# A change to a kernel

A Trainium2 kernel in Tile for eight cores. Each change is traced through the code before it is run; then its result is given, and at the end why.

## The inputs

From the reference program:

~~~python
D_MODEL = 1024
BATCH = 1
SEQ = 1024
DEPTH = 1
N_MLSTM_HEADS = 4
MLSTM_WIDTH = D_MODEL // 2
V_HEAD_DIM = MLSTM_WIDTH // N_MLSTM_HEADS
QK_HEAD_DIM = V_HEAD_DIM // 2
QK_WIDTH = N_MLSTM_HEADS * QK_HEAD_DIM
N_GATES = 4 * N_MLSTM_HEADS
CHUNK = 128
N_FOURIER_GROUPS = 4
FOURIER_WIDTH = D_MODEL - MLSTM_WIDTH
FOURIER_GROUP_DIM = FOURIER_WIDTH // N_FOURIER_GROUPS
MIX_WIDTH = MLSTM_WIDTH + FOURIER_WIDTH
IN_SPLITS = [QK_WIDTH, QK_WIDTH, MLSTM_WIDTH, MLSTM_WIDTH, FOURIER_WIDTH, N_GATES]
IN_COLS = sum(IN_SPLITS)
D_FF = 4 * D_MODEL
N_MOD = 6
ALPHA = (2 * DEPTH) ** 0.25
BETA = (8 * DEPTH) ** -0.25
LN_EPS = 1e-5
kernel_name = "hybrid_mlstm_fnet_deepnorm_adaln_block"
_first_inputs = setup_float32
_narrow_inputs = setup_float32
~~~

The reference program's inputs, by name, type and shape, before any split over the cores:

~~~text
x: bfloat16 [1, 1024, 1024]
c: bfloat16 [1, 1024]
w_ada: bfloat16 [1, 1024, 6144]
b_ada: bfloat16 [1, 6144]
w_in: bfloat16 [1, 1024, 2064]
b_gate: bfloat16 [1, 16]
mlstm_norm_w: bfloat16 [1, 512]
w_out: bfloat16 [1, 1024, 1024]
ln1_g: bfloat16 [1, 1024]
ln1_b: bfloat16 [1, 1024]
w_ff1: bfloat16 [1, 1024, 4096]
b_ff1: bfloat16 [1, 4096]
w_ff2: bfloat16 [1, 4096, 1024]
b_ff2: bfloat16 [1, 1024]
ln2_g: bfloat16 [1, 1024]
ln2_b: bfloat16 [1, 1024]
~~~

## The kernel

This version passes the check below. Parts that the changes do not touch are left out, as marked.

~~~python
import numpy as np
import ml_dtypes
import concourse.bass as bass
import concourse.tile as tile
from concourse import mybir
from concourse.libnrt import PhysicalAddress, get_dma_mask_from_physical, logical_to_physical_core_id
from concourse.kernels.custom_comms.operand import DstId, remote_transfer
F32 = mybir.dt.float32
BF = mybir.dt.bfloat16
ALU = mybir.AluOpType
ACT = mybir.ActivationFunctionType
AX = mybir.AxisListType
ALPHA = 2 ** 0.25
EPS = 1e-5
GROUP = [list(range(8))]
SHARE = {"fo": "P", "fq": "Sw", "rr": "wps", "x1p": "wp", "yy": "wp", "rx": "ln1_t", "h2": "xn", "x1": "qS", "tF": "ab", "pmf": "ab", "pmb": "wv", "tf": "ax"}
def input_shard_spec():
    all8 = ("core_a", "core_b", "hbm")
    return {
        "x": (None, all8, None),
        "w_ff1": (None, None, "hbm"),
        "b_ff1": (None, "hbm"),
        "w_ff2": (None, "hbm", None),
    }
# ... lines 25 to 37 left out
def _peer(phys):
    return phys ^ 1
def _send(cc, arm, dst_phys, src, dst, sem):
    pa = PhysicalAddress.from_phys(dst_phys)
    mask = get_dma_mask_from_physical(arm.pa.phys, dst_phys)
    cc.remote_dma_fused([remote_transfer(
        dst_ids=[DstId(rid=pa.rid, pnc=pa.pnc)], dma_engine_mask=mask,
        remote_sem=sem.sem, src=src, dst=dst)])
    return bin(mask).count("1")
def _swap(tc, cc, src, dst, sem):
    n = 0
    for arm in tc.SwitchCoreId([mybir.EngineType.Pool], n=256):
        n = _send(cc, arm, _peer(arm.pa.phys), src, dst, sem)
    trig = cc.last_trigger
    cc.wait_inc(sem, n, acquire=[dst])
    return trig
def _join(tc, cc, pairs, sem):
    n = 0
    for arm in tc.SwitchCoreId([mybir.EngineType.Pool], n=256):
        h = arm.logical % 2
        n = 0
        for src, dst in pairs:
            for phys in (_peer(arm.pa.phys), arm.pa.phys):
                n += _send(cc, arm, phys, src, dst(h), sem)
    cc.wait_inc(sem, n, acquire=[dst(h) for _, dst in pairs for h in (0, 1)])
def kernel(tc, ins, outs):
    nc = tc.nc
    V, S, G, T = nc.vector, nc.scalar, nc.gpsimd, nc.tensor
# ... lines 66 to 69 left out
    out = outs[0][0]
    pid = nc.sync.partition_id()
    head = pid // 2
    headv = nc.vector.partition_id() // 2
# ... lines 74 to 89 left out
    def after(later, earlier):
        tc.add_manual_dep(later.ins, earlier.ins.name, mybir.DependencyInfo(
            mybir.DependencyClass.Sync, mybir.DependencyReason.DATA), reason="order")
    with tc.tile_pool(name="sb", bufs=1) as sb, \
            tc.tile_pool(name="ps", bufs=8, space=bass.MemoryType.PSUM) as pp, \
            tc.manual_schedule(engines={mybir.EngineType.PE, mybir.EngineType.DVE, mybir.EngineType.Activation}):
        def bank(shape=(128, 512), dt=F32):
            return pp.tile(list(shape), dt, name="bank", tag="b")
        def st(shape, dt, name):
            return sb.tile(list(shape), dt, name=name, tag=SHARE.get(name, name))
# ... lines 100 to 103 left out
        wo = st([128, 8, 512], BF, "wo")
        wout = st([128, 8, 1024], BF, "wout")
        w1t = st([128, 8, 2048], BF, "w1t")
        w2t = st([128, 16, 1024], BF, "w2t")
# ... lines 108 to 117 left out
        epst = st([128, 1], F32, "epst")
        V.memset(epst[:], EPS)
        one1 = st([1, 128], BF, "one1")
        V.memset(one1[:], 1.0)
# ... lines 122 to 124 left out
        nc.scalar.dma_start(out=cvec[:], in_=c[0].rearrange("(p k) -> p k", k=8))
        nc.sync.dma_start(out=xs[:], in_=x)
        win_k = w_in.rearrange("(k p) n -> p k n", p=128)
        w16 = st([128, 8, 16], BF, "w16")
# ... lines 129 to 138 left out
        wsrc = w_ada.rearrange("(p k) n -> p k n", k=8)
        nc.sync.dma_start(out=wadaA[:], in_=wsrc[:, :, bass.ds(pid * 256, 256)])
        nc.gpsimd.dma_start(out=bg16[:], in_=ins["b_gate"][:, :].broadcast_to([128, 16]))
        nc.sync.dma_start(out=w16[:], in_=win_k[:, :, 2048:2064])
        wp = st([128, 8, 256], BF, "wp")
        wps = st([128, 8, 256], BF, "wps")
        nc.sync.dma_start(out=wp[:, :, 0:64], in_=win_k[:, :, bass.ds(pid * 64 + 512, 64)])
        nc.sync.dma_start(out=wp[:, :, 64:128], in_=win_k[:, :, bass.ds(pid * 64 + 1536, 64)])
        nc.sync.dma_start(out=wp[:, :, 128:192], in_=win_k[:, :, bass.ds(head * 64, 64)])
        nc.sync.dma_start(out=wp[:, :, 192:256], in_=win_k[:, :, bass.ds(head * 64 + 256, 64)])
        nc.sync.dma_start(out=badaG[:], in_=b_ada[:, bass.ds(pid * 128 + 2048, 128)])
        nc.sync.dma_start(out=badaB[:], in_=b_ada[:, bass.ds(pid * 384 + 3072, 384)])
        dft = w2t[:, 12:16, :].rearrange("p a (b c) -> p a b c", c=512)
        vaug = st([128, 8, 65], BF, "vaug")
# ... lines 153 to 169 left out
        G.tensor_copy(out=selE[64:128, :, 64:128], in_=idt[64:128, 392:400].unsqueeze(2).broadcast_to([64, 8, 64]))
        def warm(n):
            wb = bank()
            for _ in range(n):
                T.matmul(wb[:], lhsT=wz[:, 0:128], rhs=wz[:], start=True, stop=True)
        def ln_stats(src, name):
            stt = st([128, 2, 6], F32, name + "_st")
            mv = st([128, 2], F32, name + "_mv")
            rs = st([128, 1], F32, name + "_rs")
            V.bn_stats(out=stt[:, 0], in_=src[:, 0:512])
            V.bn_stats(out=stt[:, 1], in_=src[:, 512:1024])
            V.bn_aggr(out=mv[:], in_=stt[:])
            S.activation(out=rs[:], in_=mv[:, 1:2], func=ACT.Ln, bias=epst[:])
            S.activation(out=rs[:], in_=rs[:], func=ACT.Exp, scale=-0.5)
            return mv, rs
        ce = st([128, 8], F32, "ce")
        S.activation(out=ce[:], in_=cvec[:], func=ACT.Exp, scale=-1.0)
        mv, rs = ln_stats(xs, "lnx")
        V.tensor_scalar(out=ce[:], in0=ce[:], scalar1=1.0, scalar2=None, op0=ALU.add)
        V.reciprocal(out=ce[:], in_=ce[:])
        cact = st([128, 8], BF, "cact")
        V.tensor_tensor(out=cact[:], in0=ce[:], in1=cvec[:], op=ALU.mult)
        xn = st([128, 1024], BF, "xn")
        V.tensor_scalar(out=xn[:], in0=xs[:], scalar1=mv[:, 0:1], scalar2=rs[:], op0=ALU.subtract, op1=ALU.mult)
        def gemv(w, b, n, pm, ms):
            for m in ms:
                for k in range(8):
                    T.matmul(pm[:, m:m + 1], lhsT=w[:, k, m * 128:(m + 1) * 128], rhs=cact[:, k:k + 1], start=(k == 0), stop=False)
                T.matmul(pm[:, m:m + 1], lhsT=b[0:1, m * 128:(m + 1) * 128], rhs=one1[:, 0:1], start=False, stop=True)
        hown = st([128, 8, 128], BF, "hown")
        warm(2)
        cf = st([128, 5, 128], F32, "cf")
        V.tensor_copy(out=cf[:, 0:3], in_=idt[:, 0:384].rearrange("p (a b) -> p a b", a=3))
        bigm = st([128, 2, 128], BF, "bigm")
        V.tensor_scalar(out=bigm[:], in0=cf[:, 1:3], scalar1=-30000.0, scalar2=30000.0, op0=ALU.mult, op1=ALU.add)
# ... lines 205 to 218 left out
        V.tensor_copy(out=cf[:, 4], in_=idt[:, 127::-1])
        idf, triF, triB, ones, flip = [cf[:, i, :] for i in range(5)]
        negm = st([64, 16], F32, "negm")
        V.tensor_copy(out=negm[:], in_=idt[0:64, 400:416])
# ... lines 223 to 225 left out
        def mask(d):
            Mb = bank((128, 4, 128))
            T.matmul(Mb[:], lhsT=idb, rhs=bigm[:, d, :].unsqueeze(1).broadcast_to([128, 4, 128]), start=True, stop=False, skip_group_check=True)
            return Mb
        masks = {(0, 0): mask(0), (1, 1): mask(1)}
        warm(3)
        hall = [w1t[:, i, :].rearrange("p (b c) -> p b c", c=256) for i in range(4)]
        gall = st([128, 8, 16], F32, "gall")
# ... lines 234 to 236 left out
        def scale_wp(k):
            V.tensor_scalar(out=wps[:, k], in0=wp[:, k], scalar1=sc1[:, k:k + 1], scalar2=None, op0=ALU.mult)
        with tc.collective(replica_groups=GROUP, shared_outs=[h_[:] for h_ in hall] + [modA[:], gall[:]], sems=6) as cc:
            def send_h(i):
                return cc.remote_dma_broadcast_einops(hall[i][:], hown[:, 2 * i:2 * i + 2].rearrange("p k s -> p (k s)"), remote_sem=cc.sems[2 + i], repeat="R p f -> S p R f")
# ... lines 242 to 277 left out
        for d_ in (
                nc.sync.dma_start(out=wadaG[:], in_=wsrc[:, :, bass.ds(pid * 128 + 2048, 128)]),
                nc.sync.dma_start(out=wo[:, 0:4], in_=win_k[:, 0:4, 1024:1536])):
            after(d_, trig_g)
        wos = w_out.rearrange("(k p) n -> p k n", p=128)
        for k in range(8):
            G.tensor_scalar(out=hmo[:, k], in0=hown[:, k], scalar1=sc1[:, k:k + 1], scalar2=mA[:, k:k + 1], op0=ALU.mult, op1=ALU.add)
        vz = [bank((128, 4, 128)), bank((128, 4, 128))]
        qk = bank()
        def proj(k, what="qv"):
            hv = hall[k // 2][:].rearrange("p r (k s) -> p r k s", k=2)
            if "q" in what:
                T.matmul(qk[:], lhsT=wps[:, k, 128:256], rhs=hv[:, bass.ds(halfp * 4, 4), k % 2, :], start=(k == 0), stop=(k == 7))
            if "v" in what:
                for b in range(8):
                    T.matmul(vz[b // 4][:, b % 4, :], lhsT=hv[:, b, k % 2, :], rhs=wps[:, k, 0:128], start=(k == 0 and b % 4 == 0), stop=(k == 7), skip_group_check=True)
# ... lines 294 to 296 left out
        V.tensor_copy(out=gates[:].rearrange("p d g (c o) -> p c (d g) o", o=1),
                      in_=gall[:].rearrange("p c (g h) -> p c g h", h=4)[:, :, :, bass.ds(headv, 1)])
# ... lines 299 to 301 left out
        V.scalar_tensor_tensor(out=af[:], in0=fgate, scalar=-1.0, in1=fgate, op0=ALU.mult, op1=ALU.max)
        S.activation(out=af[:], in_=af[:], func=ACT.Exp, scale=-1.0)
        S.activation(out=af[:], in_=af[:], func=ACT.Ln, bias=1.0)
        lf = st([128, 2, 8], F32, "lf")
        V.scalar_tensor_tensor(out=lf[:], in0=fgate, scalar=0.0, in1=af[:], op0=ALU.min, op1=ALU.subtract)
        onesv = cf[:, 3, 0:7]
        V.tensor_tensor_scan(out=px[:, 0, 1:8], data0=onesv, data1=lf[:, 0, 0:7], initial=0.0, op0=ALU.mult, op1=ALU.add)
        V.tensor_tensor_scan(out=px[:, 1, 6::-1], data0=onesv, data1=lf[:, 1, 7:0:-1], initial=0.0, op0=ALU.mult, op1=ALU.add)
# ... lines 310 to 315 left out
        V.tensor_copy(out=Fs[:], in_=Fp[:])
        a4 = a2[:, 0:144].rearrange("p (d x) -> p d x", x=72)[:, :, 0:64].rearrange("p d (b e) -> p d b e", e=32)[:, :, :, 0:8]
        V.tensor_tensor(out=a4, in0=igate.unsqueeze(2).broadcast_to([128, 2, 2, 8]), in1=Fs[:].unsqueeze(2).broadcast_to([128, 2, 2, 8]), op=ALU.subtract)
# ... lines 319 to 325 left out
        ko = st([64, 512], BF, "ko")
        S.activation(out=ko[:], in_=qk[64:128, :], func=ACT.Identity, bias=bqk[64:128, 0:1])
        S.activation(out=qo[:], in_=qk[0:64, :], func=ACT.Identity, bias=bqk[0:64, 1:2], scale=0.125)
        Ml = st([64, 128], F32, "Ml")
        V.tensor_tensor_scan(out=Ml[:], data0=At[:], data1=zer[:], initial=0.0, op0=ALU.max, op1=ALU.max)
        dg = st([16, 16], F32, "dg")
        V.tensor_scalar(out=dg[:], in0=idf[0:16, 0:16], scalar1=Ml[0:16, 127:128], scalar2=None, op0=ALU.mult)
        Xp = bank((64, 16))
        T.matmul(Xp[:], lhsT=ones[0:16, 0:64], rhs=dg[:], start=True, stop=True)
        V.tensor_tensor(out=xm[:, 0:16], in0=Xp[:], in1=negm[:], op=ALU.add)
        pmx = st([64, 1], F32, "pmx")
        V.tensor_reduce(out=pmx[:], in_=xm[:], axis=AX.X, op=ALU.max)
        dgp = st([16, 16], F32, "dgp")
        V.tensor_scalar(out=dgp[:], in0=idf[0:16, 0:16], scalar1=pmx[0:16], scalar2=None, op0=ALU.mult)
        Md = st([64, 128], F32, "Md")
        DD = st([128, 128], BF, "DD")
        V.tensor_scalar(out=Md[:], in0=Ml[:], scalar1=pmx[:], scalar2=pmx[:], op0=ALU.max, op1=ALU.subtract)
        V.tensor_copy(out=DD[0:64], in_=Md[:])
        V.tensor_tensor(out=DD[32:64], in0=Md[32:64], in1=DD[32:64], op=ALU.subtract)
        V.tensor_copy(out=DD[64:128], in_=DD[0:64, ::-1])
# ... lines 346 to 350 left out
        V.tensor_tensor(out=exb[:], in0=a4[:, :, 0, :], in1=pmb[:].rearrange("p (d c) -> p d c", d=2), op=ALU.subtract)
# ... lines 352 to 358 left out
        S.copy(out=Atc[:], in_=At[:])
        nA = st([64, 128], F32, "nA")
        LA = st([128, 128], BF, "LA")
        qev = S.activation(out=nA[:], in_=Atc[:], func=ACT.Identity, bias=pmx[:], scale=-1.0)
        S.activation(out=LA[0:64], in_=Atc[:], func=ACT.Identity, bias=pmx[:], scale=-1.0)
        for d_ in (
                nc.sync.dma_start(out=dft[:], in_=d_t[:, :].rearrange("p (a b c) -> p a b c", a=4, b=2)),
                nc.sync.dma_start(out=cdw[:], in_=d_cd[:, :].rearrange("p (a b c) -> p a b c", a=2, b=2)),
                nc.sync.dma_start(out=wo[:, 4:8], in_=win_k[:, 4:8, 1024:1536])):
            after(d_, qev)
        V.tensor_scalar(out=Mx[0:32], in0=Ml[0:32], scalar1=pmx[0:32], scalar2=None, op0=ALU.max)
        dg2 = st([16, 2, 16], F32, "dg2")
        V.tensor_scalar(out=dg2[:, 0], in0=idf[0:16, 0:16], scalar1=Mx[0:16, 127:128], scalar2=None, op0=ALU.mult)
        V.tensor_scalar(out=dg2[:, 1], in0=idf[0:16, 0:16], scalar1=Md[0:16, 127:128], scalar2=-1.0, op0=ALU.mult, op1=ALU.mult)
        V.tensor_copy(out=Mx[64:96], in_=Mx[0:32, ::-1])
        P = st([128, 2, 8, 128], BF, "P")
        eS = st([128, 1024], BF, "eS")
        qS = st([128, 1024], BF, "qS")
        def build_P(hf, d, full=False):
            Mb = masks.pop((hf, d)) if (hf, d) in masks else mask(d)
            if full:
                T.matmul(Mb[:], lhsT=LA[:], rhs=selE[:, 4 * hf:4 * hf + 4, 64 * d:64 * d + 1].broadcast_to([128, 4, 128]), start=False, stop=False, skip_group_check=True)
            for q in range(4):
                T.matmul(Mb[:, q, :], lhsT=selE[:, 4 * hf + q, 64 * d:64 * d + 1].broadcast_to([128, 128]), rhs=DD[:], start=False, stop=(q == 3), skip_group_check=True)
            if full:
                S.activation(out=P[:, d, 4 * hf:4 * hf + 4], in_=Mb[:], func=ACT.Exp, scale=-1.0)
            else:
                for q in range(4):
                    S.activation(out=P[:, d, 4 * hf + q], in_=Mb[:, q], func=ACT.Exp, scale=-1.0, bias=exb[:, d, 4 * hf + q:4 * hf + q + 1])
        def build_eS(hf):
            eb = bank((128, 4, 128))
            for q in range(4):
                T.matmul(eb[:, q, :], lhsT=selE[:, 4 * hf + q, :], rhs=DD[:], start=True, stop=True)
            S.activation(out=eS[:, 512 * hf:512 * hf + 512], in_=eb[:].rearrange("p a b -> p (a b)"), func=ACT.Exp, scale=-1.0)
        proj(6, "v")
        build_P(0, 0)
        V.tensor_tensor(out=LA[32:64], in0=nA[32:64], in1=LA[32:64], op=ALU.subtract)
        V.tensor_copy(out=LA[64:128], in_=LA[0:64, ::-1])
# ... lines 397 to 401 left out
        V.tensor_tensor(out=ex[:, 0].rearrange("p (d c) -> p d c", d=2), in0=a4[:, :, 0, :], in1=xp[:, 0, :].rearrange("p (d c) -> p d c", d=2), op=ALU.subtract)
        V.tensor_copy(out=ex[:, 1], in_=xp[:, 1])
        V.scalar_tensor_tensor(out=ex[:, 2], in0=Fs[:].rearrange("p d c -> p (d c)"), scalar=-1.0, in1=xp[:, 2], op0=ALU.mult, op1=ALU.subtract)
        S.activation(out=ex[:], in_=ex[:], func=ACT.Exp)
# ... lines 406 to 412 left out
        for g in range(2):
            S.copy(out=zs[:, 4 * g:4 * g + 4], in_=vz[g][:, :, 64:128])
        dec = st([128, 7], F32, "dec")
        flv = exs[:, 2].rearrange("p d c -> p c d")
        G.tensor_tensor(out=zp[:, 0], in0=zs[:, 0:4], in1=zs[:, 4:8], op=ALU.add)
        G.tensor_tensor(out=zp[:, 1], in0=zs[:, 0:4], in1=zs[:, 4:8], op=ALU.subtract)
        ax = st([128, 1024], F32, "ax")
        with tc.collective(replica_groups=GROUP, shared_outs=[abr[:], hr[:], modG[:]], sems=3) as cc:
            kp = bank((128, 8, 64), BF)
            for ch in range(8):
                T.transpose(kp[:, ch, :], kT[:, ch * 128:(ch + 1) * 128], idb[0:64, 0:64])
            ks = st([128, 8, 64], BF, "ks")
            V.tensor_copy(out=ks[:], in_=kp[:])
            wv = st([128, 8, 2, 65], BF, "wv")
            for d in range(2):
                V.tensor_tensor(out=wv[:, :, d, :], in0=vaug[:], in1=exs[:, 0, d, :].unsqueeze(2).broadcast_to([128, 8, 65]), op=ALU.mult)
            V.tensor_copy(out=dec[0:64, 1:7], in_=exs[0:64, 1, 0, 1:7])
            V.tensor_copy(out=dec[64:128, 1:7], in_=exs[64:128, 1, 1, 6:0:-1])
            Ssb = st([128, 8, 128], BF, "Ssb")
            for hf in range(2):
                sp = bank((128, 4, 128))
                for q in range(4):
                    cs = slice((4 * hf + q) * 128, (4 * hf + q) * 128 + 128)
                    T.matmul(sp[:, q, :], lhsT=kT[:, cs], rhs=qT[0:64, cs], start=True, stop=True)
                S.copy(out=Ssb[:, 4 * hf:4 * hf + 4], in_=sp[:])
            build_eS(0)
            build_eS(1)
            pmg = bank((128, 1))
            gemv(wadaG, badaG, 1, pmg, (0,))
            modg = st([128, 1], F32, "modg")
            V.tensor_copy(out=modg[:], in_=pmg[:])
            i3 = cc.remote_dma_broadcast_einops(modG[:], modg[:], remote_sem=cc.sems[2], repeat="R p f -> S p (R f)")
            masks[0, 1] = mask(1)
            kv = bank((128, 7, 65))
            for i in range(7):
                T.matmul(kv[0:64, i, :], lhsT=ks[:, i, :], rhs=wv[:, i, 0, :], start=True, stop=True)
                T.matmul(kv[64:128, i, :], lhsT=ks[:, 7 - i, :], rhs=wv[:, 7 - i, 1, :], start=True, stop=True)
            bz = bank((64, 1))
            for k in range(8):
                T.matmul(bz[:], lhsT=wp[:, k, 64:128], rhs=shb[:, k:k + 1], start=(k == 0), stop=(k == 7))
            S.mul(out=bqk[0:64, 2:3], in_=bz[:], mul=32.0)
            build_P(0, 1)
            eo = [bank(), bank()]
            Es, Os = eo[0][0:64], eo[1][64:128]
            for k in range(4):
                for i, o in enumerate((Es, Os)):
                    T.matmul(o, lhsT=zp[:, i, k, :], rhs=dft[:, k, i, :], start=(k == 0), stop=(k == 3))
            def v4(ap):
                return ap.rearrange("p (r t) -> p r t", t=64)
            build_P(1, 0, True)
            modb = st([128, 16], BF, "modb")
            cc.wait_inc(cc.sems[2], i3, acquire=[modG[:]])
            S.copy(out=modb[:, 0:8], in_=modG[:])
            S.copy(out=ab[:, 0:4, 0, 0, :], in_=v4(Es[:, 0:256]))
            S.copy(out=ab[:, 4:8, 0, 0, :], in_=v4(Es[:, 256:0:-1]))
            S.copy(out=ab[:, 0, 1, 0, 1:64], in_=Es[:, 257:320])
            S.copy(out=ab[:, 1:4, 1, 0, :], in_=v4(Es[:, 320:512]))
            S.mul(out=ab[:, 4, 1, 0, 1:64], in_=Es[:, 511:448:-1], mul=-1.0)
            S.mul(out=ab[:, 5:8, 1, 0, :], in_=v4(Es[:, 448:256:-1]), mul=-1.0)
            C = st([128, 7, 65], F32, "C")
            Cb = st([128, 7, 65], BF, "Cb")
            Sw = st([128, 2, 8, 128], BF, "Sw")
            g1b = st([128, 1024], BF, "g1b")
            g2b = st([128, 1024], BF, "g2b")
            def mod_row(n0):
                gbs = []
                for hf in range(2):
                    gb = bank((128, 4, 128))
                    for q in range(4):
                        n = n0 + 4 * hf + q
                        T.matmul(gb[:, q, :], lhsT=modb[:, n:n + 1].broadcast_to([128, 128]), rhs=idb, start=True, stop=True)
                    gbs.append(gb)
                return gbs
            def mod_out(dst, gbs):
                for hf, gb in enumerate(gbs):
                    S.activation(out=dst[:, 512 * hf:512 * hf + 512], in_=gb[:].rearrange("p a b -> p (a b)"), func=ACT.Identity, bias=1.0)
            def weigh(hf, d, eng):
                return eng.tensor_tensor(out=Sw[:, d, 4 * hf:4 * hf + 4], in0=Ssb[:, 4 * hf:4 * hf + 4], in1=P[:, d, 4 * hf:4 * hf + 4], op=ALU.mult)
            weigh(0, 1, G)
            weigh(0, 0, V)
            c0 = V.tensor_copy(out=C[:, 0], in_=kv[:, 0])
            for d_ in (
                    nc.sync.dma_start(out=wout[:, 4:8], in_=wos[:, 4:8]),
                    nc.sync.dma_start(out=wout[:, 0:2], in_=wos[:, 0:2])):
                after(d_, c0)
            for i in range(1, 7):
                V.scalar_tensor_tensor(out=C[:, i], in0=C[:, i - 1], scalar=dec[:, i:i + 1], in1=kv[:, i], op0=ALU.mult, op1=ALU.add)
                if i == 3:
                    V.tensor_tensor(out=qS[:], in0=qT[:], in1=eS[:], op=ALU.mult)
                    V.tensor_copy(out=Cb[:, 0:4], in_=C[:, 0:4])
                    weigh(1, 1, V)
            V.tensor_copy(out=Cb[:, 4:7], in_=C[:, 4:7])
            w10 = weigh(1, 0, V)
            after(G.tensor_scalar(out=ax[:], in0=xs[:], scalar1=ALPHA, scalar2=None, op0=ALU.mult), w10)
            V.tensor_copy(out=ab[:, 0:4, 0, 1, :], in_=v4(Os[:, 0:256]))
            V.tensor_copy(out=ab[:, 4:8, 0, 1, :], in_=v4(Os[:, 255::-1]))
            S.copy(out=ab[:, 0:4, 1, 1, :], in_=v4(Os[:, 256:512]))
            S.activation(out=ab[:, 0, 0, 0, 0:1], in_=Es[:, 0:1], func=ACT.Identity, bias=bqk[0:64, 2:3])
            ab_done = S.mul(out=ab[:, 4:8, 1, 1, :], in_=v4(Os[:, 511:255:-1]), mul=-1.0)
            def gate_o(op_, ks_):
                for k in ks_:
                    T.matmul(op_[:], lhsT=hmo[:, k, :], rhs=wo[:, k, :], start=(k == 0), stop=(k == 7))
            hd = st([128, 8, 2, 64], BF, "hd")
            hs_ = st([128, 8, 64], BF, "hs_")
            den = st([128, 8, 2], F32, "den")
            def num(pairs):
                nb = [bank((128, 4, 65)) for _ in pairs]
                for q in range(4):
                    for (hf, d), b_ in zip(pairs, nb):
                        ch = 4 * hf + q
                        T.matmul(b_[:, q, :], lhsT=Sw[:, d, ch, :], rhs=vaug[:, ch, :], start=True, stop=(ch == 7 * d))
                    for (hf, d), b_ in zip(pairs, nb):
                        ch = 4 * hf + q
                        j = (ch - 1) if d == 0 else (6 - ch)
                        if j >= 0:
                            T.matmul(b_[:, q, :], lhsT=qS[64 * d:64 * d + 64, ch * 128:ch * 128 + 128], rhs=Cb[64 * d:64 * d + 64, j, :], start=False, stop=True)
                return nb
            def div(nm):
                for hf in range(2):
                    sl = slice(4 * hf, 4 * hf + 4)
                    for d in range(2):
                        dp = nm[hf, d][:, :, 64:65]
                        V.scalar_tensor_tensor(out=den[:, sl, d:d + 1], in0=dp, scalar=-1.0, in1=flv[:, sl, d:d + 1], op0=ALU.mult, op1=ALU.max)
                for hf in range(2):
                    sl = slice(4 * hf, 4 * hf + 4)
                    for d in range(2):
                        V.tensor_tensor(out=den[:, sl, d:d + 1], in0=nm[hf, d][:, :, 64:65], in1=den[:, sl, d:d + 1], op=ALU.max)
                V.reciprocal(out=den[:], in_=den[:])
                for ch in range(4, 8):
                    S.activation(out=hd[:, ch, 0], in_=nm[1, 0][:, ch - 4, 0:64], func=ACT.Copy, scale=den[:, ch, 0:1])
                for hf, d in ((0, 0), (0, 1), (1, 1)):
                    sl = slice(4 * hf, 4 * hf + 4)
                    V.tensor_tensor(out=hd[:, sl, d], in0=nm[hf, d][:, :, 0:64], in1=den[:, sl, d].unsqueeze(2).broadcast_to([128, 4, 64]), op=ALU.mult)
                return V.tensor_tensor(out=hs_[:], in0=hd[:, :, 0], in1=hd[:, :, 1], op=ALU.add)
            def scale_wout(k, eng, c0=0, c1=1024):
                return eng.tensor_tensor(out=wout[:, k, c0:c1], in0=wout[:, k, c0:c1], in1=g1b[:, c0:c1], op=ALU.mult)
            i1 = cc.remote_dma_broadcast_einops(abr[:], ab[:].rearrange("p r a w t -> p r (a w t)"), remote_sem=cc.sems[0], rearrange="R P S F -> S P R F")
            trig_ab = cc.last_trigger
            for d_ in (
                    nc.sync.dma_start(out=rows["mlstm_norm_w"][:], in_=ins["mlstm_norm_w"][:, :].broadcast_to([128, 512])),
                    nc.sync.dma_start(out=wout[:, 2:4], in_=wos[:, 2:4])):
                after(d_, ab_done)
            kv = bz = eo = Es = Os = None
            nm = {}
            for p_, b_ in zip([(0, 0), (1, 1)], num([(0, 0), (1, 1)])):
                nm[p_] = b_
            warm(1)
            for p_, b_ in zip([(0, 1), (1, 0)], num([(0, 1), (1, 0)])):
                nm[p_] = b_
            op_ = bank()
            gate_o(op_, range(8))
            hs_done = div(nm)
            eg = st([128, 512], F32, "eg")
            S.activation(out=eg[:], in_=op_[:], func=ACT.Exp, scale=-1.0)
            mod_out(g1b, mod_row(0))
            cc.wait_inc(cc.sems[0], i1, acquire=[abr[:]])
            i2 = cc.remote_dma_broadcast_einops(hr[:], hs_[:], remote_sem=cc.sems[1], rearrange="R P S F -> S P R F")
            trig_h = cc.last_trigger
            V.tensor_scalar(out=eg[:], in0=eg[:], scalar1=1e18, scalar2=None, op0=ALU.min)
            for k in range(2):
                scale_wout(k, V, 0, 512)
            for k in (3, 2):
                after(scale_wout(k, G), trig_h)
            cc.wait_inc(cc.sems[1], i2, acquire=[hr[:]])
        for d_ in (
                nc.sync.dma_start(out=wadaB[:], in_=wsrc[:, :, bass.ds(pid * 384 + 3072, 384)]),
                nc.sync.dma_start(out=b1r[:], in_=ins["b_ff1"][0].rearrange("(k p) -> k p", p=128)),
                nc.sync.dma_start(out=rows["ln1_g"][:], in_=ins["ln1_g"][:, :].broadcast_to([128, 1024])),
                nc.sync.dma_start(out=rows["ln1_b"][:], in_=ins["ln1_b"][:, :].broadcast_to([128, 1024]))):
            after(d_, hs_done)
        w1s = w1.rearrange("(k p) n -> p k n", p=128)
        w2s = w2.rearrange("(k p) n -> p k n", p=128)
        def load_w1(i, dep):
            after(nc.sync.dma_start(out=w1t[:, :, 512 * i:512 * i + 512], in_=w1s[:, :, 512 * i:512 * i + 512]), dep)
        load_w1(0, hs_done)
        load_w1(1, hs_done)
        yT = st([128, 8, 128], BF, "yT")
        fp = bank((128, 4, 64, 2))
        abr4 = abr[:].rearrange("p (g j) (a w t) -> p g j a t w", j=2, a=2, w=2)
        for g in range(4):
            for j in range(2):
                for q in range(2):
                    T.matmul(fp[:, g], lhsT=cdw[:, j, q, :], rhs=abr4[:, g, j, q], start=(j == 0 and q == 0), stop=(j == 1 and q == 1))
        S.copy(out=yT[:, 4:8], in_=fp[:].rearrange("p g t w -> p g (t w)"))
        sg = st([128, 512], BF, "sg")
        S.activation(out=eg[:], in_=eg[:], func=ACT.Ln, bias=1.0)
        S.activation(out=sg[:], in_=eg[:], func=ACT.Exp, scale=-1.0)
        mf = [bank(), bank()]
        for k in range(4, 8):
            for hf in range(2):
                T.matmul(mf[hf][:], lhsT=yT[:, k, :], rhs=wout[:, k, 512 * hf:512 * hf + 512], start=(k == 4), stop=(k == 7))
        tF = st([128, 1024], F32, "tF")
        def fourier(hf):
            hs = slice(512 * hf, 512 * hf + 512)
            V.tensor_tensor(out=tF[:, hs], in0=mf[hf][:], in1=g1b[:, hs], op=ALU.mult)
        hrv = hr[:].rearrange("p (h j) e -> p h (j e)", j=2)
        hst = st([128, 4, 6], F32, "hst")
        hmv = st([128, 4, 2], F32, "hmv")
        hrs = st([128, 4], F32, "hrs")
        yn = st([128, 4, 128], BF, "yn")
        for h in range(4):
            V.bn_stats(out=hst[:, h], in_=hrv[:, h])
        for h in range(4):
            V.bn_aggr(out=hmv[:, h], in_=hst[:, h])
        for k in range(2):
            scale_wout(k, V, 512, 1024)
        S.activation(out=hrs[:].unsqueeze(2), in_=hmv[:, :, 1:2], func=ACT.Ln, bias=epst[:])
        S.activation(out=hrs[:], in_=hrs[:], func=ACT.Exp, scale=-0.5)
        gate = st([128, 512], BF, "gate")
        V.tensor_tensor(out=gate[:], in0=sg[:], in1=rows["mlstm_norm_w"][:], op=ALU.mult)
        hnb = st([128, 4], F32, "hnb")
        V.scalar_tensor_tensor(out=hnb[:].unsqueeze(2), in0=hmv[:, :, 0:1], scalar=-1.0, in1=hrs[:].unsqueeze(2), op0=ALU.mult, op1=ALU.mult)
        for h in range(4):
            if h < 3:
                V.tensor_scalar(out=yn[:, h], in0=hrv[:, h], scalar1=hmv[:, h, 0:1], scalar2=hrs[:, h:h + 1], op0=ALU.subtract, op1=ALU.mult)
            else:
                S.activation(out=yn[:, h], in_=hrv[:, h], func=ACT.Identity, scale=hrs[:, h:h + 1], bias=hnb[:, h:h + 1])
        V.tensor_tensor(out=yn[:], in0=yn[:], in1=gate[:].rearrange("p (h e) -> p h e", h=4), op=ALU.mult)
        warm(3)
        yp = bank((128, 4, 128), BF)
        for h in range(4):
            T.transpose(yp[:, h, :], yn[:, h, :], idb)
        fourier(0)
        V.tensor_copy(out=yT[:, 0:4], in_=yp[:])
        fourier(1)
        XP = [slice(0, 384), slice(384, 768), slice(768, 1024)]
        for p in XP:
            (V if p.start == 768 else G).tensor_tensor(out=ax[:, p], in0=ax[:, p], in1=tF[:, p], op=ALU.add)
        mx = [bank(), bank(), bank()]
        x1p = st([128, 1024], F32, "x1p")
        def stat_tiles(name):
            return st([128, 3], F32, name + "_s"), st([128, 2], F32, name + "_q"), st([128, 6], F32, name + "_c")
        junk = st([128, 640], BF, "junk")
        def squares(src, bias, out_):
            S.activation(out=junk[:, 0:src.shape[1]], in_=src, func=ACT.Square, bias=bias, accum_out=out_)
        def rsqrt(c, q_):
            S.activation(out=c[:, 5:6], in_=q_, func=ACT.Ln, scale=1.0 / 1024, bias=c[:, 4:5])
            S.activation(out=c[:, 5:6], in_=c[:, 5:6], func=ACT.Exp, scale=-0.5)
        def minus_mean(c, s_):
            V.tensor_scalar(out=c[:, 1:2], in0=c[:, 3:4], scalar1=s_[:, 2:3], scalar2=-1.0 / 1024, op0=ALU.add, op1=ALU.mult)
        as_, aq, ac = stat_tiles("sa")
        bs_, bq, bc = stat_tiles("sc")
        ah, bh = st([128, 1], F32, "sa_h"), st([128, 1], F32, "sc_h")
        for i, p in enumerate(XP):
            w = p.stop - p.start
            for k in (0, 1, 3, 2):
                T.matmul(mx[i][:, 0:w], lhsT=yT[:, k, :], rhs=wout[:, k, p], start=(k == 0), stop=(k == 2))
            V.scalar_tensor_tensor(out=x1p[:, p], in0=ax[:, p], scalar=1.0, in1=mx[i][:, 0:w], op0=ALU.mult, op1=ALU.add, accum_out=as_[:, i:i + 1])
            if i == 0:
                V.tensor_scalar(out=ah[:], in0=as_[:, 0:1], scalar1=-1.0 / 384, scalar2=None, op0=ALU.mult)
                squares(x1p[:, p], ah[:], aq[:, 0:1])
            elif i == 2:
                V.tensor_tensor(out=ac[:, 3:4], in0=as_[:, 0:1], in1=as_[:, 1:2], op=ALU.add)
        minus_mean(ac, as_)
        squares(x1p[:, 384:1024], ac[:, 1:2], aq[:, 1:2])
        x1 = st([128, 1024], BF, "x1")
        t1 = st([128, 1024], F32, "ln1_t")
        lg = rows["ln1_g"]
        pg = slice(0, 256)
        G.tensor_tensor(out=t1[:, pg], in0=x1p[:, pg], in1=lg[:, pg], op=ALU.mult)
        def centre(p):
            V.scalar_tensor_tensor(out=t1[:, p], in0=x1p[:, p], scalar=ac[:, 1:2], in1=lg[:, p], op0=ALU.add, op1=ALU.mult)
        V.tensor_scalar(out=ac[:, 0:1], in0=aq[:, 0:1], scalar1=1024 * EPS, scalar2=1.0 / 1024, op0=ALU.add, op1=ALU.mult)
        V.tensor_scalar(out=ac[:, 2:3], in0=ac[:, 1:2], scalar1=ah[:], scalar2=(384 / 1024) ** 0.5, op0=ALU.subtract, op1=ALU.mult)
        centre(slice(256, 640))
        V.scalar_tensor_tensor(out=ac[:, 4:5], in0=ac[:, 2:3], scalar=ac[:, 2:3], in1=ac[:, 0:1], op0=ALU.mult, op1=ALU.add)
        centre(slice(640, 1024))
        rsqrt(ac, aq[:, 1:2])
        mg = st([128, 256], F32, "mg")
        G.tensor_scalar(out=mg[:], in0=lg[:, pg], scalar1=ac[:, 1:2], scalar2=None, op0=ALU.mult)
        G.tensor_tensor(out=t1[:, pg], in0=t1[:, pg], in1=mg[:], op=ALU.add)
        pm2 = bank((128, 3))
        gemv(wadaB, badaB, 3, pm2, (0, 1, 2))
        modm2 = st([128, 3], F32, "modm2")
        mev = V.tensor_copy(out=modm2[:], in_=pm2[:])
        with tc.collective(replica_groups=GROUP, shared_outs=[modB[:]], sems=1, alternate_barrier_sems=True) as cc:
            i3 = cc.remote_dma_broadcast_einops(modB[:], modm2[:], remote_sem=cc.sems[0], repeat="R p f -> S p R f")
            load_w1(2, mev)
            cc.wait_inc(cc.sems[0], i3, acquire=[modB[:]])
        mB = modB[:].rearrange("p r m -> p (r m)")
        sh2 = mB[:, 0:8]
        sc2 = st([128, 8], F32, "sc2")
        G.tensor_scalar(out=sc2[:], in0=mB[:, 8:16], scalar1=1.0, scalar2=None, op0=ALU.add)
        G.tensor_copy(out=modb[:, 8:16], in_=mB[:, 16:24])
        warm(14)
        b1p = bank((128, 16), BF)
        T.transpose(b1p[:], b1r[:], idt[0:16, 0:16])
        b1f = st([128, 16], F32, "b1f")
        g2p = mod_row(8)
        warm(2)
        for i, p in enumerate((slice(512, 640), slice(640, 1024), slice(0, 512))):
            x1_done = V.scalar_tensor_tensor(out=x1[:, p], in0=t1[:, p], scalar=ac[:, 5:6], in1=rows["ln1_b"][:, p], op0=ALU.mult, op1=ALU.add, accum_out=bs_[:, i:i + 1])
            if i == 0:
                G.tensor_scalar(out=bh[:], in0=bs_[:, 0:1], scalar1=-1.0 / 128, scalar2=None, op0=ALU.mult)
            elif i == 1:
                G.tensor_tensor(out=bc[:, 3:4], in0=bs_[:, 0:1], in1=bs_[:, 1:2], op=ALU.add)
                squares(x1[:, 512:1024], bh[:], bq[:, 0:1])
            else:
                squares(x1[:, p], bh[:], bq[:, 1:2])
        minus_mean(bc, bs_)
        V.tensor_scalar(out=bc[:, 0:1], in0=bq[:, 0:1], scalar1=1024 * EPS, scalar2=1.0 / 1024, op0=ALU.add, op1=ALU.mult)
        V.tensor_scalar(out=bc[:, 2:3], in0=bc[:, 1:2], scalar1=bh[:], scalar2=None, op0=ALU.subtract)
        V.tensor_scalar(out=bc[:, 3:4], in0=bh[:], scalar1=bc[:, 1:2], scalar2=None, op0=ALU.subtract)
        V.scalar_tensor_tensor(out=bc[:, 4:5], in0=bc[:, 2:3], scalar=bc[:, 3:4], in1=bc[:, 0:1], op0=ALU.mult, op1=ALU.add)
        rsqrt(bc, bq[:, 1:2])
        load_w1(3, x1_done)
        h2 = st([128, 1024], BF, "h2")
        for hf in range(2):
            V.tensor_scalar(out=h2[:, 512 * hf:512 * hf + 512], in0=x1[:, 512 * hf:512 * hf + 512], scalar1=bc[:, 1:2], scalar2=bc[:, 5:6], op0=ALU.add, op1=ALU.mult)
        h2T = st([128, 8, 128], BF, "h2T")
        via_v = (0, 2, 4, 6, 7)
        slot = {0: (0, 0), 1: (1, 0), 2: (2, 0), 3: (3, 0), 4: (4, 0), 6: (4, 1), 7: (4, 2), 5: (3, 1)}
        tps = [bank((128, n, 128), BF) for n in (1, 1, 1, 2, 3)]
        for k in range(8):
            T.transpose(tps[slot[k][0]][:, slot[k][1], :], h2[:, k * 128:(k + 1) * 128], idb)
        for k in range(8):
            src = tps[slot[k][0]][:, slot[k][1], :]
            if k in via_v:
                h2_done = V.tensor_scalar(out=h2T[:, k], in0=src, scalar1=sc2[:, k:k + 1], scalar2=sh2[:, k:k + 1], op0=ALU.mult, op1=ALU.add)
            else:
                S.activation(out=h2T[:, k], in_=src, func=ACT.Identity, scale=sc2[:, k:k + 1], bias=sh2[:, k:k + 1])
        S.copy(out=b1f[:], in_=b1p[:])
        mod_out(g2b, g2p)
        h2P = st([128, 8, 128], BF, "h2P")
        with tc.collective(replica_groups=GROUP, shared_outs=[h2P[:]], sems=1, alternate_barrier_sems=True) as cc:
            _swap(tc, cc, h2T[:].rearrange("p k s -> p (k s)"), h2P[:].rearrange("p k s -> p (k s)"), cc.sems[0])
        pmf = st([128, 2, 3, 128], F32, "pmf")
        pmb = st([128, 2, 3, 128], BF, "pmb")
        for h in range(2):
            V.tensor_tensor(out=pmf[:, 0, 0, 64 * h:64 * h + 64], in0=idf[:, 0:64], in1=idf[:, 64:128], op=ALU.add)
        V.tensor_tensor(out=pmf[:, 1, 0, 0:32], in0=pmf[:, 0, 0, 0:32], in1=pmf[:, 0, 0, 32:64], op=ALU.add)
        for h in range(1, 4):
            pm_done = V.tensor_copy(out=pmf[:, 1, 0, 32 * h:32 * h + 32], in_=pmf[:, 1, 0, 0:32])
        for t, w_ in ((0, 512), (1, 256)):
            V.tensor_scalar(out=pmf[:, t, 1], in0=pmf[:, t, 0], scalar1=-0.5 / 1024, scalar2=None, op0=ALU.mult)
            V.scalar_tensor_tensor(out=pmf[:, t, 2], in0=idf, scalar=0.5 / w_, in1=pmf[:, t, 1], op0=ALU.mult, op1=ALU.add)
            V.tensor_scalar(out=pmf[:, t, 1], in0=pmf[:, t, 0], scalar1=1.0 / 1024, scalar2=None, op0=ALU.mult)
        V.tensor_copy(out=pmb[:], in_=pmf[:])
        for i in range(4):
            after(nc.sync.dma_start(out=w2t[:, 4 * i:4 * i + 4], in_=w2s[:, 4 * i:4 * i + 4]), pm_done)
            if i == 3:
                after(nc.sync.dma_start(out=rows["b_ff2"][:], in_=ins["b_ff2"][:, :].broadcast_to([128, 1024])), pm_done)
        for nm in ("ln2_g", "ln2_b"):
            for h in range(2):
                after(nc.sync.dma_start(out=rows[nm][64 * h:64 * h + 64], in_=ins[nm][:, 512 * h:512 * h + 512].broadcast_to([64, 512])), pm_done)
            for h in range(4):
                after(nc.sync.dma_start(out=rows[nm + "q"][32 * h:32 * h + 32], in_=ins[nm][:, 256 * h:256 * h + 256].broadcast_to([32, 256])), pm_done)
        def scale_w2(ks_, eng):
            for k in ks_:
                eng.tensor_tensor(out=w2t[:, k], in0=w2t[:, k], in1=g2b[:], op=ALU.mult)
        def ff1(hsrc, name, act, per_group):
            r = st([128, 16, 128], BF, name)
            for q4 in range(4):
                fb = bank((128, 4, 128))
                for q, k in ([(q, k) for k in range(8) for q in range(4)] if q4 == 0 else [(q, k) for q in range(4) for k in range(8)]):
                    qq = 4 * q4 + q
                    st_ = (k == 0 and q == 0) if q4 == 0 else (k == 0)
                    T.matmul(fb[:, q, :], lhsT=w1t[:, k, qq * 128:qq * 128 + 128], rhs=hsrc[:, k, :], start=st_, stop=(k == 7), skip_group_check=(q4 == 0))
                for q in range(4):
                    qq = 4 * q4 + q
                    if q4 in act:
                        S.activation(out=r[:, qq], in_=fb[:, q], func=ACT.Relu, bias=b1f[:, qq:qq + 1])
                    else:
                        V.tensor_scalar(out=r[:, qq], in0=fb[:, q], scalar1=b1f[:, qq:qq + 1], scalar2=0.0, op0=ALU.add, op1=ALU.max)
                V.tensor_tensor(out=r[:, 4 * q4:4 * q4 + 4], in0=r[:, 4 * q4:4 * q4 + 4], in1=r[:, 4 * q4:4 * q4 + 4], op=ALU.mult)
                per_group(q4)
            return r
        scale_w2((3, 7, 11, 15), G)
        rr = st([128, 1024], F32, "rr")
        G.tensor_tensor(out=rr[:], in0=g2b[:], in1=rows["b_ff2"][:], op=ALU.mult)
        early, late = {3: (0, 1, 2)}, {0: (4, 5, 6), 1: (8, 9, 10), 3: (12, 13, 14)}
        fo = ff1(h2T, "fo", (0, 2), lambda q: scale_w2(early.get(q, ()), V))
        fq = ff1(h2P, "fq", (1, 3), lambda q: scale_w2(late.get(q, ()), V))
        rx = st([128, 2, 512], F32, "rx")
        def fill_rx(r0, n, out_):
            w = 8 * n
            for h in range(128 // n):
                V.scalar_tensor_tensor(out=out_[n * h:n * h + n], in0=x1[r0:r0 + n, w * h:w * h + w], scalar=ALPHA, in1=rr[r0:r0 + n, w * h:w * h + w], op0=ALU.mult, op1=ALU.add)
        fill_rx(0, 64, rx[:, 0])
        fill_rx(64, 32, rx[:, 1, 0:256])
        KS = list(range(14)) + [15, 14]
        def ff2(r, r0, n, yb, step=None):
            w = 8 * n
            for i, k in enumerate(KS):
                for h in range(128 // n):
                    T.matmul(yb[n * h:n * h + n], lhsT=r[:, k, r0:r0 + n], rhs=w2t[:, k, w * h:w * h + w], start=(i == 0), stop=(i == 15))
                if step is not None:
                    step(i)
        snd = st([128, 2, 512], BF, "snd")
        rcv = st([128, 2, 512], BF, "rcv")
        yy = st([128, 2, 512], F32, "yy")
        fin = st([128, 2, 512], BF, "fin")
        lc = st([128, 3, 8], F32, "lc")
        lcb = st([128, 3, 4], BF, "lcb")
        junk = st([128, 512], BF, "fjunk")
        tf = st([128, 2, 512], F32, "tf")
        class Last:
            def __init__(self, t):
                self.n = 64 if t == 0 else 32
                self.w = 8 * self.n
                cs = slice(0, 512) if t == 0 else slice(256 * t - 256, 256 * t)
                self.yy, self.rx, self.tf, self.fin = [a[:, min(t, 1), cs] for a in (yy, rx, tf, fin)]
                self.c = lc[:, t]
                self.g, self.b = [rows[nm + ("" if t == 0 else "q")] for nm in ("ln2_g", "ln2_b")]
                self.mats = (pmf if t == 2 else pmb)[:, min(t, 1)]
                self.parts = 1 if t == 2 else 2
                self.cb = lcb[:, t]
                self.sc = 0.5 / self.w ** 0.5
            def rows(self, yb):
                c = self.c
                V.scalar_tensor_tensor(out=self.yy, in0=yb, scalar=1.0, in1=self.rx, op0=ALU.mult, op1=ALU.add, accum_out=c[:, 0:1])
                if self.parts == 1:
                    return
                V.tensor_scalar(out=c[:, 1:2], in0=c[:, 0:1], scalar1=-self.sc / self.w, scalar2=None, op0=ALU.mult)
                S.activation(out=junk[:, 0:self.w], in_=self.yy, func=ACT.Square, scale=self.sc, bias=c[:, 1:2], accum_out=c[:, 2:3])
                self.split(0, 0)
            def split(self, i, o):
                if self.parts == 2:
                    V.tensor_copy(out=self.cb[:, o:o + 1], in_=self.c[:, i:i + 1])
                    V.tensor_tensor(out=self.cb[:, o + 1:o + 2], in0=self.c[:, i:i + 1], in1=self.cb[:, o:o + 1], op=ALU.subtract)
            def joined(self, out_, mat, i, o):
                for n in range(self.parts):
                    T.matmul(out_, lhsT=self.mats[:, mat, :], rhs=self.c[:, i:i + 1] if self.parts == 1 else self.cb[:, o + n:o + n + 1], start=(n == 0), stop=(n == self.parts - 1))
            def means(self):
                c = self.c
                mp = bank((128, 2))
                if self.parts == 1:
                    self.joined(mp[:, 0:1], 1, 0, 0)
                    V.tensor_scalar(out=c[:, 4:5], in0=mp[:, 0:1], scalar1=shf[:, 0:1], scalar2=None, op0=ALU.subtract)
                    V.tensor_scalar(out=c[:, 5:6], in0=mp[:, 0:1], scalar1=-1.0, scalar2=shf[:, 0:1], op0=ALU.mult, op1=ALU.add)
                    V.tensor_copy(out=c[:, 3:4], in_=mp[:, 0:1])
                    V.scalar_tensor_tensor(out=c[:, 5:6], in0=c[:, 4:5], scalar=c[:, 5:6], in1=epst[:], op0=ALU.mult, op1=ALU.add)
                    V.scalar_tensor_tensor(out=self.tf, in0=self.yy, scalar=c[:, 3:4], in1=self.g[:], op0=ALU.subtract, op1=ALU.mult)
                    return
                for i in range(2):
                    self.joined(mp[:, i:i + 1], 1 + i, 0, 0)
                V.tensor_copy(out=c[:, 3:5], in_=mp[:])
                V.scalar_tensor_tensor(out=c[:, 5:6], in0=c[:, 4:5], scalar=c[:, 4:5], in1=c[:, 2:3], op0=ALU.mult, op1=ALU.add)
                self.split(5, 2)
            def centre(self):
                c = self.c
                V.scalar_tensor_tensor(out=self.tf, in0=self.yy, scalar=c[:, 3:4], in1=self.g[:], op0=ALU.subtract, op1=ALU.mult)
            def finish(self):
                c = self.c
                vp = bank((128, 1))
                self.joined(vp[:], 0, 2 if self.parts == 1 else 5, 2)
                S.activation(out=c[:, 6:7], in_=vp[:], func=ACT.Ln, bias=c[:, 5:6] if self.parts == 1 else epst[:], scale=self.w / 256.0)
                S.activation(out=c[:, 7:8], in_=c[:, 6:7], func=ACT.Exp, scale=-0.5)
            def result(self):
                c = self.c
                V.scalar_tensor_tensor(out=self.fin, in0=self.tf, scalar=c[:, 7:8], in1=self.b[:], op0=ALU.mult, op1=ALU.add)
# ... lines 864 to 867 left out
        def arms(tc_, n=256):
            for arm in tc_.SwitchCoreId([mybir.EngineType.Pool], n=n):
                rank = arm.logical % 8
                base = arm.logical - rank
                yield arm, rank, (lambda r, base=base, arm=arm: logical_to_physical_core_id(base + r, arm.node_id_4 & 1, trn_type="TRN2"))
        def bits(phys, r):
            return bin(get_dma_mask_from_physical(phys(r), phys(0))).count("1")
        with tc.collective(replica_groups=GROUP, shared_outs=[rcv[:], fA[:], fB[:], fC[:]], sems=11, alternate_barrier_sems=True) as cc:
            def collect(last, dst, sems, local=None):
                n, w = last.n, last.w
                per = 128 // n
                for arm, rank, phys in arms(tc):
                    mask = get_dma_mask_from_physical(arm.pa.phys, phys(0))
                    on = [i for i in range(16) if mask >> i & 1]
                    pa = PhysicalAddress.from_phys(phys(0))
                    p0 = n * (rank % per)
                    cc.remote_dma_fused([remote_transfer(
                        dst_ids=[DstId(rid=pa.rid, pnc=pa.pnc)], dma_engine_mask=sum(1 << i for i in on[h::per]), remote_sem=sems[rank * len(sems) // 8].sem,
                        src=last.fin[n * h:n * h + n], dst=dst[p0:p0 + n, rank // per, w * h:w * h + w]) for h in range(per)], **({} if local is None else {'local_sem': local}))
            def receive(last, dst, sems):
                per = 128 // last.n
                for arm, rank, phys in arms(tc):
                    if rank == 0:
                        for g in range(2):
                            m = 4 // per
                            cc.wait_inc(sems[g], sum(bits(phys, r) for r in range(4 * g, 4 * g + 4)), acquire=[dst[:, m * g:m * g + m]])
            def step(k):
                if k == 7:
                    la.means()
                    la.centre()
# ... lines 898 to 921 left out
            def join(t, l_):
                V.scalar_tensor_tensor(out=l_.rx, in0=l_.rx, scalar=1.0, in1=rcv[:, 1, 256 * t:256 * t + 256], op0=ALU.mult, op1=ALU.add, **({"accum_out": shf[:, 2:3]} if t == 1 else {}))
            def middle():
                mp = bank((128, 1))
                for n in range(2):
                    T.matmul(mp[:], lhsT=pmb[:, 1, 1, :], rhs=lcb[:, 2, n:n + 1], start=(n == 0), stop=(n == 1))
                V.tensor_copy(out=shf[:, 0:1], in_=mp[:])
                V.tensor_scalar(out=shf[:, 1:2], in0=mp[:], scalar1=-lc_.sc, scalar2=None, op0=ALU.mult)
            def step_b(k):
                if k == 8:
                    lb.means()
                if k == 12:
                    middle()
# ... lines 935 to 943 left out
            lb.result()
            S.activation(out=junk[:, 0:256], in_=lc_.yy, func=ACT.Square, scale=lc_.sc, bias=shf[:, 1:2], accum_out=lc_.c[:, 2:3])
            collect(lb, fB, cc.sems[6:8])
            receive(lb, fB, cc.sems[6:8])
# ... lines 948 to 952 left out
        for g in range(4):
            nc.sync.dma_start(out=outv[0:64, 2 * g:2 * g + 2].rearrange("t r c -> r t c"), in_=fA[:, g])
        for r0, f in ((64, fB), (96, fC)):
            for g in range(2):
                (nc.sync, nc.scalar)[g].dma_start(out=outv[r0:r0 + 32, 4 * g:4 * g + 4].rearrange("t r c -> r t c"), in_=f[:, g])
~~~

## The check

Each version is built for the chip and then run in the instruction-level simulator with its race detector on. The run must end, and the outputs must be finite and agree with the reference within bounds. A version can fail by a data race, a semaphore race, a deadlock, NaN or inf, wrong values, a read of memory that it has not written, or a refusal by the build. The simulator fills memory that was never written with NaN and refuses most reads of bytes that still belong to an earlier tile. Tile gives a tile its slot at its first write; tiles of one tag take their slots in the order in which the code first writes them, while other ready work may be reordered; a deadlock over slots is found when the kernel is built. The race detector takes semaphore waits and drains, with what follows from them, as order. Queue order serves between TensorE's matmuls and transposes, except in the row-tile case below; on another engine it does not order a compute instruction's write after an earlier compute instruction's read, whatever the distance. It also counts as data races, when nothing orders them, two engines on one PSUM bank and 32-partition quadrant, reads included; two matmuls from different row tiles of one tiling mode into one bank and quadrant; and two Pool instructions in which different Q7 cores both read or both write the same 16 partitions, the cores being counted from each operand's start partition. A wait on an engine's compute instruction covers its earlier compute instructions. Most reads of SBUF or PSUM bytes last written under another tensor's name are refused, padding included.

## Change 1, to the kernel above

~~~diff
--- before.py
+++ after.py
@@ -550,7 +550,7 @@
             trig_ab = cc.last_trigger
             for d_ in (
                     nc.sync.dma_start(out=rows["mlstm_norm_w"][:], in_=ins["mlstm_norm_w"][:, :].broadcast_to([128, 512])),
-                    nc.sync.dma_start(out=wout[:, 2:4], in_=wos[:, 2:4])):
+                    nc.sync.dma_start(out=wout[:, 3], in_=wos[:, 3])):
                 after(d_, ab_done)
             kv = bz = eo = Es = Os = None
             nm = {}
@@ -569,12 +569,12 @@
             i2 = cc.remote_dma_broadcast_einops(hr[:], hs_[:], remote_sem=cc.sems[1], rearrange="R P S F -> S P R F")
             trig_h = cc.last_trigger
             V.tensor_scalar(out=eg[:], in0=eg[:], scalar1=1e18, scalar2=None, op0=ALU.min)
-            for k in range(2):
-                scale_wout(k, V, 0, 512)
+            scale_wout(0, V, 0, 512)
             for k in (3, 2):
                 after(scale_wout(k, G), trig_h)
             cc.wait_inc(cc.sems[1], i2, acquire=[hr[:]])
         for d_ in (
+                nc.sync.dma_start(out=wout[:, 2], in_=wos[:, 2]),
                 nc.sync.dma_start(out=wadaB[:], in_=wsrc[:, :, bass.ds(pid * 384 + 3072, 384)]),
                 nc.sync.dma_start(out=b1r[:], in_=ins["b_ff1"][0].rearrange("(k p) -> k p", p=128)),
                 nc.sync.dma_start(out=rows["ln1_g"][:], in_=ins["ln1_g"][:, :].broadcast_to([128, 1024])),
@@ -593,9 +593,9 @@
             for j in range(2):
                 for q in range(2):
                     T.matmul(fp[:, g], lhsT=cdw[:, j, q, :], rhs=abr4[:, g, j, q], start=(j == 0 and q == 0), stop=(j == 1 and q == 1))
+        S.activation(out=eg[:], in_=eg[:], func=ACT.Ln, bias=1.0)
         S.copy(out=yT[:, 4:8], in_=fp[:].rearrange("p g t w -> p g (t w)"))
         sg = st([128, 512], BF, "sg")
-        S.activation(out=eg[:], in_=eg[:], func=ACT.Ln, bias=1.0)
         S.activation(out=sg[:], in_=eg[:], func=ACT.Exp, scale=-1.0)
         mf = [bank(), bank()]
         for k in range(4, 8):
@@ -614,8 +614,8 @@
             V.bn_stats(out=hst[:, h], in_=hrv[:, h])
         for h in range(4):
             V.bn_aggr(out=hmv[:, h], in_=hst[:, h])
-        for k in range(2):
-            scale_wout(k, V, 512, 1024)
+        scale_wout(1, V, 0, 512)
+        scale_wout(0, V, 512, 1024)
         S.activation(out=hrs[:].unsqueeze(2), in_=hmv[:, :, 1:2], func=ACT.Ln, bias=epst[:])
         S.activation(out=hrs[:], in_=hrs[:], func=ACT.Exp, scale=-0.5)
         gate = st([128, 512], BF, "gate")
@@ -628,12 +628,13 @@
             else:
                 S.activation(out=yn[:, h], in_=hrv[:, h], func=ACT.Identity, scale=hrs[:, h:h + 1], bias=hnb[:, h:h + 1])
         V.tensor_tensor(out=yn[:], in0=yn[:], in1=gate[:].rearrange("p (h e) -> p h e", h=4), op=ALU.mult)
-        warm(3)
+        warm(1)
         yp = bank((128, 4, 128), BF)
         for h in range(4):
             T.transpose(yp[:, h, :], yn[:, h, :], idb)
         fourier(0)
         V.tensor_copy(out=yT[:, 0:4], in_=yp[:])
+        scale_wout(1, V, 512, 1024)
         fourier(1)
         XP = [slice(0, 384), slice(384, 768), slice(768, 1024)]
         for p in XP:
@@ -710,9 +711,9 @@
             else:
                 squares(x1[:, p], bh[:], bq[:, 1:2])
         minus_mean(bc, bs_)
-        V.tensor_scalar(out=bc[:, 0:1], in0=bq[:, 0:1], scalar1=1024 * EPS, scalar2=1.0 / 1024, op0=ALU.add, op1=ALU.mult)
         V.tensor_scalar(out=bc[:, 2:3], in0=bc[:, 1:2], scalar1=bh[:], scalar2=None, op0=ALU.subtract)
         V.tensor_scalar(out=bc[:, 3:4], in0=bh[:], scalar1=bc[:, 1:2], scalar2=None, op0=ALU.subtract)
+        V.tensor_scalar(out=bc[:, 0:1], in0=bq[:, 0:1], scalar1=1024 * EPS, scalar2=1.0 / 1024, op0=ALU.add, op1=ALU.mult)
         V.scalar_tensor_tensor(out=bc[:, 4:5], in0=bc[:, 2:3], scalar=bc[:, 3:4], in1=bc[:, 0:1], op0=ALU.mult, op1=ALU.add)
         rsqrt(bc, bq[:, 1:2])
         load_w1(3, x1_done)
~~~

### Trace

1. The hunks, in order.
- Hunk 1: the load after `ab_done` shrinks from `wout[:, 2:4]` to `wout[:, 3]`. It touches SBUF tile `wout` [128, 8, 1024] BF.
- Hunk 2: the V loop over k = 0, 1 on columns 0:512 becomes `scale_wout(0, V, 0, 512)`. The G loop `for k in (3, 2)` stays. After the collective, a load of `wout[:, 2]` becomes the first member of the tuple that is ordered after `hs_done`.
- Hunk 3: the Ln on `eg` moves ahead of the S copy from `fp` to `yT[:, 4:8]`.
- Hunk 4: the V loop on columns 512:1024 becomes `scale_wout(1, V, 0, 512)` and `scale_wout(0, V, 512, 1024)`.
- Hunk 5: `warm(3)` becomes `warm(1)`, and `scale_wout(1, V, 512, 1024)` is placed between the `yT[:, 0:4]` copy and `fourier(1)`.
- Hunk 6: the write of `bc[:, 0:1]` moves below the writes of `bc[:, 2:3]` and `bc[:, 3:4]`.

2. Hunk 1: which rows of `wout` does each load now cover? After `c0` come `wout[:, 4:8]` from `wos[:, 4:8]` and `wout[:, 0:2]` from `wos[:, 0:2]`. After `ab_done` comes `wout[:, 3]` from `wos[:, 3]`. The shapes agree: `wos` is `w_out.rearrange("(k p) n -> p k n", p=128)`, so index 3 gives [128, 1024] on both sides, 2048 bytes per partition in BF. Covered at this point are rows 0, 1, 3, 4, 5, 6 and 7. Row 2 has no printed writer yet.

3. Hunk 2, the G loop, run by hand. First trip: k = 3, and `scale_wout(3, G)` issues `tensor_tensor(out=wout[:, 3, 0:1024], in0=wout[:, 3, 0:1024], in1=g1b[:, 0:1024], op=mult)`. Row 3 was loaded in step 2, and `g1b` was written by `mod_out(g1b, mod_row(0))` above, so this trip has its inputs.
Second and last trip: k = 2, reading `wout[:, 2, 0:1024]`. Which write precedes it in the code? The only printed load of row 2 is now `nc.sync.dma_start(out=wout[:, 2], in_=wos[:, 2])`, in the tuple after the `with tc.collective(...)` block has closed. That statement is traced later than the G multiply.

4. Could the framework place the load before the multiply anyway? Dependencies are formed from the tile access history in the order the code is traced. When the multiply is traced, row 2 has no load to depend on. When the load is traced, it finds an earlier read and an earlier write of the same bytes, so it receives write-after-read and write-after-write edges to the multiply. `after(d_, hs_done)` only adds a wait on the V add that produces `hs_`; it removes no edge. The load is therefore held until the multiply has finished, on every schedule. The added order points the wrong way, and no race arises.

5. What does the multiply read? `wout` is created by `st([128, 8, 1024], BF, "wout")`. `SHARE` holds no entry that maps to or from "wout", so its tag is its own and no other tile lies in its slot. Its first printed write is the load after `c0`, and nothing printed touches row 2. Some setup lines are left out and could in principle use part of `wout` as scratch, as `dft` uses `w2t` and `hall` uses `w1t`; on the printed lines row 2 has never been written. The multiply thus reads 2048 never-written bytes per partition, which the simulator holds as NaN.

6. What follows if that read were tolerated? The multiply's product would be overwritten by the load with the raw `wos[:, 2]`. No later line scales row 2: hunks 4 and 5 scale rows 0 and 1 only. The block `for k in (0, 1, 3, 2): T.matmul(mx[i][:, 0:w], lhsT=yT[:, k, :], rhs=wout[:, k, p], ...)` would take row 2 without the factor `g1b`, which is one plus the gate modulation. The NaN would not persist in row 2, but head 2's contribution would lack its gate. This is a second consequence, met later: wrong values.

7. Do rows 0 and 1 keep full coverage? Row 0: columns 0:512 in hunk 2 and 512:1024 in hunk 4. Row 1: columns 0:512 in hunk 4 and 512:1024 in hunk 5. Each half is multiplied once. The last, for row 1, is traced ahead of the `mx` loop whose matmuls read row 1 at `XP` slices 0:384, 384:768 and 768:1024, so the reads at 384:768 and 768:1024 depend on it. Both operands sit in SBUF in the same partitions, which is legal for V.

8. Hunk 3: does the moved Ln still see the clamped `eg`? `V.tensor_scalar(out=eg[:], ..., scalar1=1e18, ..., op0=ALU.min)` is inside the collective, earlier in the code, and the Exp into `sg` still follows the Ln. The copy into `yT[:, 4:8]` still precedes the `mf` matmuls that read it. The data flow is unchanged.

9. Hunk 5: `warm(1)` still calls `bank()` once and issues one start/stop matmul into it, so the sequence of tag "b" slots keeps the same number of tiles. Only two filler matmuls disappear, and nothing reads their result. Placing the V scaling before `fourier(1)` touches `wout` and `g1b` only; `fourier(1)` reads `mf[1]` and `g1b`. No wait cycle forms, because the scaling depends on loads and on `g1b`, all earlier.

10. Hunk 6: do the reordered statistics read one another? `bc[:, 2:3]` reads `bc[:, 1:2]` and `bh`; `bc[:, 3:4]` reads `bh` and `bc[:, 1:2]`; `bc[:, 0:1]` reads `bq[:, 0:1]`. The old `bc[:, 3:4]` is consumed by `minus_mean` ahead of its rewrite. The consumer `bc[:, 4:5]` takes columns 2, 3 and 0 after all three. Columns 2 and 3 do not depend on column 0, so the swap keeps the values.

11. The DMA itself and deadlock: the moved load on the sync queue waits for `hs_done` and the G multiply. The multiply waits for `trig_h` and `g1b`, neither of which sits behind this load. The multiply does not need `wadaB` or the later loads. The run can progress, so no hang hides the fault.

12. Weighing. The certain fault is the G multiply of row 2, traced ahead of the sole printed load of that row: it reads memory never written, on every schedule. Later, the row would be used unscaled, which would give wrong values if unseen scratch use had made those bytes readable. NaN would arise at the same instruction, as the consequence of the unwritten read. The forecast is a failure by the read of unwritten memory, with wrong values as the alternative.

Verdict before the run: it reads memory that it has not written, or goes out of bounds (chance of passing: 3 in 100).

### Result

The version read memory that it had not written, or went out of bounds.

~~~text
concourse.bass_interp.WorkerFailure: Worker process crashed during simulation: 3 (exit code 1), 6 (exit code 1), 7 (exit code 1), 8 (exit code 1)
Worker 3 raised RuntimeError: Attempt to read data for sbuf tensor wout_115 (id: 10) accessed memory that's uninitialized
(The other workers' errors are in this exception's `raised`, and on stderr.)
~~~

## Trying a fix

Step 5 found this fault: worker 3's uninitialized read of `wout_115` (id 10) fits the k = 2 multiply in `for k in (3, 2)`. The load of `wout[:, 2]` must be traced before that multiply. Moving the load keeps its order after `hs_done` and cures step 6 too.

~~~diff
--- before.py
+++ after.py
@@ -571,9 +571,9 @@
             V.tensor_scalar(out=eg[:], in0=eg[:], scalar1=1e18, scalar2=None, op0=ALU.min)
             scale_wout(0, V, 0, 512)
+            after(nc.sync.dma_start(out=wout[:, 2], in_=wos[:, 2]), hs_done)
             for k in (3, 2):
                 after(scale_wout(k, G), trig_h)
             cc.wait_inc(cc.sems[1], i2, acquire=[hr[:]])
         for d_ in (
-                nc.sync.dma_start(out=wout[:, 2], in_=wos[:, 2]),
                 nc.sync.dma_start(out=wadaB[:], in_=wsrc[:, :, bass.ds(pid * 384 + 3072, 384)]),
                 nc.sync.dma_start(out=b1r[:], in_=ins["b_ff1"][0].rearrange("(k p) -> k p", p=128)),
~~~

The k = 2 multiply now finds the load as its earlier write and waits for it, and the `mx` matmuls read the scaled row. The load waits for the V add behind `hs_done`, which needs nothing of row 2, so no cycle forms. No tile or semaphore count changes. The remaining risk is a second fault in the other hunks, whose data flow traces clean, so a pass is likely. Chance of passing: 92 in 100.

The patched version passed the check.

The pass confirms that tracing the load ahead of the k = 2 multiply is enough under the check; the patched version was not run on a chip. The patch cures the fault and keeps the split load and its order after `hs_done`; only the load's place in the last tuple is given up. Moving the k = 2 multiply below that tuple, still ahead of the `mx` matmuls, is another place to mend; it was not tried. Hunks 3 to 6 passed together, none tested alone.

## Why change 1 failed

Tile derives dependencies from the order in which accesses are traced: a reader waits only for writes traced before it, and `after(d_, hs_done)` adds an edge and takes none away. That rule comes from Tile's dependency tracking. Before the change, the load of `wout[:, 2:4]` after `ab_done` was traced ahead of both Pool multiplies and protected row 2.

A chip would compute wrong values. The multiply would work on leftover bytes, then the load would overwrite the product, and the `mx` matmuls would use row 2 without its gate. Not run.

The trace in hindsight. The forecast was right. Steps 3 to 5 decided it, and they hold. Step 5 left open that omitted setup lines might use row 2 as scratch; the message settles that bytes read from `wout` were unwritten. Step 6 named a second consequence, row 2 used unscaled; in the patched version the load precedes the multiply, so it is absent there. The scalings of step 7 and the hunks of steps 8 to 10 stand unchanged in the patched version, whose pass supports those steps under the check.

To carry over. When a load is moved later in a Tile kernel, list every in-place or reading instruction on those rows, on every engine, and confirm that the load is still traced before each one that needs the loaded data; an `after` edge to some earlier event does not move it ahead of them.
